# A change to a kernel

A Trainium2 kernel in raw Bass. Each change is traced through the code before it is run; then its result is given, and at the end why.

## The inputs

From the reference program:

~~~python
D_MODEL = 1024
BATCH = 1
SEQ = 1024
DEPTH = 2
HEAD_DIM = 64
N_MIXERS = 4
HEADS_PER_MIXER = D_MODEL // (N_MIXERS * HEAD_DIM)
GROUP_WIDTH = HEADS_PER_MIXER * HEAD_DIM
MIX_WIDTH = N_MIXERS * GROUP_WIDTH
BLOCK = 128
NORM_EPS = 1e-6
MLA_Q_RANK = 192
MLA_KV_RANK = 128
MLA_NOPE = 32
MLA_ROPE = 32
MLA_V = HEAD_DIM
ROPE_BASE = 10000.0
DILATED_PAIRS = ((128, 1), (512, 4), (2048, 16))
DIL_ALIGN = BLOCK * 16
SWA_WINDOW = 128
SWA_KV_HEADS = 2
SWA_GROUP = HEADS_PER_MIXER // SWA_KV_HEADS
N_GROUPS = 4
EXPERTS_PER_GROUP = 8
N_EXPERTS = N_GROUPS * EXPERTS_PER_GROUP
TOP_K = 2
D_EXPERT = 256
EXPERT_BLOCK = 128
IN_SPLITS = (MLA_Q_RANK, MLA_KV_RANK, MLA_ROPE, 3 * GROUP_WIDTH, 3 * GROUP_WIDTH, HEADS_PER_MIXER, GROUP_WIDTH, 2 * SWA_KV_HEADS * HEAD_DIM)
IN_WIDTH = sum(IN_SPLITS)
kernel_name = 'hybrid_headgroup_mla_dilated_fox_swa_hmoe'
_drawn_inputs = setup_inputs
def setup_inputs(seed: int = 0) -> dict:
    key = jax.random.key(seed)
    ks = jax.random.split(key, 20)
    def nrm(k, shape, scale):
        return jax.random.normal(k, shape, jnp.float32) * scale
    def gain(k, shape):
        return 1.0 + 0.02 * jax.random.normal(k, shape, jnp.float32)
    H = HEADS_PER_MIXER
    return {
        'x': nrm(ks[0], (BATCH, SEQ, D_MODEL), 1.0),
        'norm1_g': gain(ks[1], (DEPTH, D_MODEL)),
        'w_in': nrm(ks[2], (DEPTH, D_MODEL, IN_WIDTH), D_MODEL ** -0.5),
        'mla_gcq': gain(ks[3], (DEPTH, MLA_Q_RANK)),
        'mla_gckv': gain(ks[4], (DEPTH, MLA_KV_RANK)),
        'mla_wuq': nrm(ks[5], (DEPTH, MLA_Q_RANK, H * (MLA_NOPE + MLA_ROPE)), MLA_Q_RANK ** -0.5),
        'mla_wukv': nrm(ks[6], (DEPTH, MLA_KV_RANK, H * (MLA_NOPE + MLA_V)), MLA_KV_RANK ** -0.5),
        'qk_gq': gain(ks[7], (DEPTH, N_MIXERS, HEAD_DIM)),
        'qk_gk': gain(ks[8], (DEPTH, N_MIXERS, HEAD_DIM)),
        'fox_bf': 2.0 + 0.5 * jax.random.normal(ks[9], (DEPTH, H), jnp.float32),
        'sink': nrm(ks[10], (DEPTH, H), 0.5),
        'w_o': nrm(ks[11], (DEPTH, MIX_WIDTH, D_MODEL), 0.5 * MIX_WIDTH ** -0.5),
        'norm2_g': gain(ks[12], (DEPTH, D_MODEL)),
        'w_rg': nrm(ks[13], (DEPTH, D_MODEL, N_GROUPS), D_MODEL ** -0.5),
        'b_rg': nrm(ks[14], (DEPTH, N_GROUPS), 0.01),
        'w_re': nrm(ks[15], (DEPTH, D_MODEL, N_EXPERTS), D_MODEL ** -0.5),
        'b_re': nrm(ks[16], (DEPTH, N_EXPERTS), 0.01),
        'w1': nrm(ks[17], (DEPTH, N_EXPERTS, D_MODEL, D_EXPERT), D_MODEL ** -0.5),
        'w3': nrm(ks[18], (DEPTH, N_EXPERTS, D_MODEL, D_EXPERT), D_MODEL ** -0.5),
        'w2': nrm(ks[19], (DEPTH, N_EXPERTS, D_EXPERT, D_MODEL), D_EXPERT ** -0.5),
    }
def setup_inputs(seed=0):
    import zlib
    import numpy as np
    out = dict(_drawn_inputs(seed))
    spreads = {}
    factors = {'norm1_g': 2.763,
     'mla_gcq': 6.918,
     'mla_gckv': 5.742,
     'qk_gq': 3.596,
     'qk_gk': 4.575,
     'sink': 8.0}
    for name, (base, spread) in spreads.items():
        noise = np.random.default_rng([zlib.crc32(name.encode()), seed]).standard_normal(out[name].shape)
        drawn = base * np.exp(spread * noise) if base else spread * noise
        out[name] = jnp.asarray(drawn.astype(out[name].dtype))
    for name, factor in factors.items():
        out[name] = (out[name] * factor).astype(out[name].dtype)
    return out
~~~

## The kernel

This version passes the check below. Parts that the changes do not touch are left out, as marked.

~~~python
import itertools
from contextlib import ExitStack
import concourse.bass as bass
from concourse import mybir
ALU = mybir.AluOpType
ACT = mybir.ActivationFunctionType
AX = mybir.AxisListType
F32 = mybir.dt.float32
I32 = mybir.dt.int32
U32 = mybir.dt.uint32
P = 128
EPS = 1e-6
NEG = -1e30
HD = 64
HEADS = 4
MIXERS = 4
# ... lines 17 to 24 left out
        self.sem, self.per_pass = sem, per_pass
    def at(self, done, k):
        return done * self.per_pass + k
def trunk(nc, ins, consts, scratch, out):
    x_in = ins["x"]
    _, SEQ, D = x_in.shape
    L = ins["w_in"].shape[0]
    NT = SEQ // P
    KT = D // P
    E = ins["w1"].shape[1]
# ... lines 35 to 37 left out
    R = NG + E
# ... lines 39 to 46 left out
    with ctx:
        def sb(name, shape, dt=F32):
            return ctx.enter_context(nc.sbuf_tensor(name, shape, dt))
        def counted(name, per_pass):
            return Signal(ctx.enter_context(nc.semaphore(name)), per_pass)
        r_proj = sb("r_proj", [P, NT * sum(widths)])
        r_win = sb("r_win", [P, KT * W1D])
        r_tile = sb("r_tile", [P, 8 * SEQ])
        bank_pairs = [ctx.enter_context(nc.psum_tensor(f"banks{b}", [P, 1024], F32)) for b in range(4)]
        banks = [bank_pairs[b // 2][:, 512 * (b % 2):512 * (b % 2) + 512] for b in range(8)]
        fixed = sb("fixed", [P, 5 * P + 2 * NT * (NROPE // 2) + 1 + 2 * NT + 2])
        ident, ones, upto, before = (fixed[:, n * P:(n + 1) * P] for n in range(4))
        iota = fixed[:, 4 * P:5 * P]
        after = itertools.accumulate((5 * P, NT * NROPE, 1, 2 * NT, 1, 1))
        cos_sin, pick, targets, key_col, expert_col = (fixed[:, a:b] for a, b in itertools.pairwise(after))
# ... lines 62 to 81 left out
        cum = sb("cum", [P, NT, HEADS])
# ... lines 83 to 89 left out
        s.NT = NT
        s.NG = NG
        s.R = R
# ... lines 93 to 95 left out
        s.r_win = r_win
# ... lines 97 to 107 left out
            def _(sp):
                def load_x(j):
                    sp.dma_start(r_tile[:, j * D:(j + 1) * D], x_f[j * P:(j + 1) * P]).then_inc(
                        project_sems.x[j].sem, 16)
                sp.dma_start(fixed[:, :], consts["fixed"]).then_inc(start_loads.sem, 16)
                load_x(0)
            @block.vector
            def _(dve):
                nc.vector.memset(eps[:, :], EPS)
                nc.vector.memset(gain_raw[:, :], 1.0)
                nc.vector.memset(gain_qk[:, :], 1.0)
                nc.vector.memset(gain_lat[:, :], 1.0)
                nc.vector.memset(junk[:, :], 0.0).then_inc(start_sets.sem, 1)
        s.project_sems = project_sems
        s.D = D
        s.E = E
        s.F = F
        s.PER = PER
        s.SEQ = SEQ
        s.bank_pairs = bank_pairs
# ... lines 128 to 132 left out
        s.before = before
        s.consts = consts
        s.cos_sin = cos_sin
        s.cum = cum
# ... lines 137 to 141 left out
        s.ident = ident
        s.iota = iota
# ... lines 144 to 146 left out
        s.pick = pick
# ... lines 148 to 150 left out
        s.r_proj = r_proj
# ... lines 152 to 175 left out
        for layer in range(L):
# ... lines 177 to 182 left out
            def _(sp):
                for w_in in project_sems.w_in:
                    sp.wait_ge(w_in.sem, 16 * L)
                sp.wait_ge(project_sems.small.sem, project_sems.small.at(L, 0))
class Shared:
    pass
def bcast(ap, shape):
    return ap.to_broadcast(shape)
# ... lines 191 to 218 left out
def load_w_in(sp, s, g, layer, chunks=range(len(CHUNKS))):
# ... lines 220 to 223 left out
    sig = s.counted
    NT = s.NT
# ... lines 226 to 238 left out
    g.mm = sig("projected", 6 * NT)
# ... lines 240 to 257 left out
    half = s.NT // 2
# ... lines 259 to 270 left out
def project(nc, s, g, layer, block):
    P_, NT, KT = P, s.NT, s.KT
    D = s.D
# ... lines 274 to 286 left out
    bk = s.banks
# ... lines 288 to 293 left out
    def blockfn(block):
        @block.sync
        def _(sp):
            if layer == 0:
                load_w_in(sp, s, g, 0, (0,))
                sp.dma_start(x_t[1], s.x_f[P:2 * P]).then_inc(g.x[1].sem, 16)
                load_w_in(sp, s, g, 0, range(1, len(CHUNKS)))
            sp.dma_start(w_l[:, 0:GW], ins["mla_wuq"][layer][0:128]).then_inc(g.wl.sem, 16)
            sp.dma_start(w_l[0:64, GW:2 * GW], ins["mla_wuq"][layer][128:192]).then_inc(g.wl.sem, 16)
            sp.dma_start(w_l[:, 2 * GW:2 * GW + 384], ins["mla_wukv"][layer]).then_inc(g.wl.sem, 16)
            for dst, src in late_tables(s, layer):
                sp.dma_start(dst, src).then_inc(g.late.sem, 16)
            for t in range(NT):
                j = t % 2
                if layer > 0:
                    sp.wait_ge(g.xa.sem, g.xa.at(layer - 1, 4 * (t + 1)))
                    sp.dma_start(s.out_f[t * P:(t + 1) * P], x_t[j]).then_inc(g.xs[j].sem, 16)
                if t + 2 < NT:
                    sp.wait_ge(g.uT.sem, g.uT.at(layer, 2 * (t + 1)))
                    if layer > 0:
                        load_y(sp, s, g, t + 2)
                        sp.wait_ge(g.xs[j].sem, g.xs[j].at(layer - 1, 16 * (t // 2 + 1)))
                    sp.dma_start(x_t[j], (s.x_f if layer == 0 else s.h_dram)[(t + 2) * P:(t + 3) * P]).then_inc(
                        g.x[j].sem, 16)
# ... lines 318 to 325 left out
            def tile(i, j, last):
                t = 2 * i + j
                def chunk(c):
                    n = 6 * j + c
                    b = n % 3
                    if layer == 0 or c < 2:
                        pe.wait_ge(g.w_in[c].sem, g.w_in[c].at(layer, 16))
                    if c == 0:
                        pe.wait_ge(g.uT.sem, g.uT.at(layer, 2 * t + 2))
                    prev = n - 3
                    reads = 7 * (prev // 6) + (prev % 6 + 1) + (1 if prev % 6 >= 4 else 0)
                    if n > 0:
                        pe.wait_ge(g.mo.sem, g.mo.at(layer, 14 * i + reads + 3))
                    for k in range(KT):
                        mm = pe.matmul(bk[b][:, 0:CHUNKS[c]], uT[j][:, k, :], w_ch[c][:, k, :],
                                       start=(k == 0), stop=(k == KT - 1))
                    mm.then_inc(g.mm.sem, 1)
                chunk(0)
                chunk(1)
                if not last:
                    transpose_x(i + (j + 1) // 2, (j + 1) % 2)
                chunk(2)
                chunk(3)
                pe.wait_ge(g.mo.sem, g.mo.at(layer, 7 * t + 4))
                for n, (a, b) in enumerate(((0, 128), (128, 192), (192, 320))):
                    mm = pe.transpose(bk[5][0:b - a, n * P:(n + 1) * P], lat[j][:, a:b], s.ident[:, :])
                mm.then_inc(g.lT.sem, 1)
                chunk(4)
                chunk(5)
                pe.wait_ge(g.lo.sem, g.lo.at(layer, 3 * t + 3))
                pe.wait_ge(g.wl.sem, layer * 48 + 48)
                pe.wait_ge(g.ao.sem, g.ao.at(layer, 4 * t + 1))
                pe.matmul(bk[6][:, 0:GW], latT[j][:, 0, :], w_l[:, 0:GW], start=True, stop=False)
                pe.matmul(bk[6][:, 0:GW], latT[j][0:64, 1, :], w_l[0:64, GW:2 * GW], start=False, stop=True)
                pe.matmul(bk[7][:, 0:384], latT[j][:, 2, :], w_l[:, 2 * GW:2 * GW + 384],
                          start=True, stop=True).then_inc(g.am.sem, 1)
# ... lines 362 to 369 left out
        def _(act):
# ... lines 371 to 384 left out
            def tile(i, j, last):
# ... lines 386 to 408 left out
                nc.scalar.activation(latT_flat[j][:, 192:320], lat[j][:, 192:320], ACT.Square, scale=128 ** -0.5,
                                     accum_out=s.rl[:, j, 0, 1:2]).then_inc(g.l_sq.sem, 1)
                act.wait_ge(g.l_sq.sem, g.l_sq.at(layer, 2 * t + 2))
                nc.scalar.activation(s.rl[:, j, 1, :], s.rl[:, j, 0, :], ACT.Sqrt,
                                     bias=s.eps[:, 0:1]).then_inc(g.l_rt.sem, 1)
# ... lines 414 to 424 left out
                for n in range(3):
                    q = 64 if n == 1 else P
                    nc.scalar.activation(latT[j][0:q, n, :], bk[5][0:q, n * P:(n + 1) * P], ACT.Copy,
                                         scale=s.gain_lat[0:q, n:n + 1]).then_inc(g.lo.sem, 1)
# ... lines 429 to 445 left out
        def _(dve):
# ... lines 447 to 473 left out
            def tile(i, j, last):
                t = 2 * i + j
                if not last:
                    evac_x(i + (j + 1) // 2, (j + 1) % 2)
                if layer > 0 and not (isinstance(i, int) and i == NT // 2 - 1):
                    add_rows(i + 1, j)
                if t > 0:
                    head_scales(g.hrt.at(layer, t), s.rs[:, t - 1, :])
                if last:
                    sum_squares(g.sq.at(layer, 4 * t + 1), s.ssq[:, t, 8:16], sqb[:, 512:1024])
                dve.wait_ge(g.l_rt.sem, g.l_rt.at(layer, t + 1))
                nc.vector.reciprocal(s.rl[:, j, 2, :], s.rl[:, j, 1, :]).then_inc(g.l_r.sem, 1)
                pa = pm[0][:, t, :]
                kva = bk[7][:, 0:384].rearrange("p (h c) -> p h c", h=HEADS)
                ka = pa[:, GW:2 * GW].rearrange("p (h c) -> p h c", h=HEADS)
                if last:
                    head_scales(g.hrt.at(layer, NT), s.rs[:, t, 8:16])
                dve.wait_ge(g.am.sem, g.am.at(layer, t + 1))
                dve.wait_ge(g.l_r.sem, g.l_r.at(layer, t + 1))
                nc.vector.tensor_scalar(pa[:, 0:GW], bk[6][:, 0:GW], s.rl[:, j, 2, 0:1], None,
                                        ALU.mult).then_inc(g.ao.sem, 1)
                nc.vector.tensor_scalar(ka[:, :, 0:NNOPE], kva[:, :, 0:NNOPE], s.rl[:, j, 2, 1:2], None,
                                        ALU.mult).then_inc(g.ao.sem, 1)
                nc.vector.tensor_scalar(pa[:, 2 * GW:3 * GW].rearrange("p (h c) -> p h c", h=HEADS),
                                        kva[:, :, NNOPE:NNOPE + HD], s.rl[:, j, 2, 1:2], None,
                                        ALU.mult).then_inc(g.ao.sem, 1)
                nc.vector.tensor_tensor(ka[:, :, NNOPE:HD],
                                        bcast(lat[j][:, 320:352].unsqueeze(1), [P, HEADS, NROPE]),
                                        bcast(s.ones[:, 0:NROPE].unsqueeze(1), [P, HEADS, NROPE]),
                                        ALU.mult).then_inc(g.ao.sem, 1)
                if not last:
                    sum_squares(g.sq.at(layer, 4 * t + 4), s.ssq[:, t, :], sqb)
# ... lines 506 to 527 left out
        def _(pool):
# ... lines 529 to 534 left out
            def scale(t, m):
# ... lines 536 to 578 left out
MIXER_OF = (1, 0, 2, 3)
# ... lines 580 to 584 left out
        self.qb, self.j = qb, j
        self.kb0 = max(0, qb - 1) if m == 3 else 0
        self.nb = qb + 1 - self.kb0
        self.nk = self.nb * P
        self.bank, self.at = bank, at
class Step:
    def __init__(self, i, pair, k, blocks, last):
        self.i, self.pair, self.k, self.last = i, pair, k, last
# ... lines 593 to 595 left out
        self.items, at = [], 0
        for n, qb in enumerate(blocks):
# ... lines 598 to 602 left out
        self.slot = i % 3
        self.groups = [(g, min(4, at - g)) for g in range(0, at, 4)]
def plan_steps(nt):
    steps = []
    for pair in range(PAIRS):
# ... lines 608 to 614 left out
def plan_ring(steps):
    ring = [("qk", (0, q), "va"[q % 2]) for q in range(4)]
    for st in steps:
# ... lines 618 to 623 left out
    ring.append(("norm", (PAIRS - 1, 1), "a"))
    return ring
def norm_at(st):
    out = []
    if st.k == 0 and st.pair > 0:
        out.append((st.pair - 1, 1))
    if st.k == 2:
# ... lines 631 to 637 stand in the diff
    if st.window:
        return [(st.pair + 1, 2 * st.k + n) for n in range(2)] if st.k < 2 else []
    return [(st.pair + 1, st.k)] if st.k < 4 else []
def attend_signals(s):
    sig = s.counted
    NT = s.NT
    steps = plan_steps(NT)
    ring = plan_ring(steps)
    n = len(steps)
# ... lines 647 to 652 stand in the diff
    g.wo = sig("w_o_loaded", 16)
    g.lg = sig("logits_done", n)
    g.mx = sig("logits_biased", sum(len(st.items) for st in steps))
    g.nf = sig("sink_floors", sum(len(st.items) for st in steps if st.window) // 2)
    g.ex = sig("weights_ready", sum(len(st.items) for st in steps))
    g.tp = sig("ring_filled", len(ring))
    g.ra = sig("ring_emptied_scalar", sum(who == "a" for _, _, who in ring))
    g.rv = sig("ring_emptied_vector", sum(who == "v" for _, _, who in ring))
    g.pv = sig("values_summed", n)
# ... lines 662 to 664 left out
    g.on = sig("heads_normalised", 2 * PAIRS)
    return g
def attend(nc, s, g, layer, block):
    NT, SEQ = s.NT, s.SEQ
    HALF = NT // 2
    bk, pm = s.banks, s.pm
    w = s.r_win
    steps = plan_steps(NT)
    ring = plan_ring(steps)
    ring_at = {(kind, key): n for n, (kind, key, _) in enumerate(ring)}
    def cut(at, n, count):
        return [w[:, at + j * n:at + (j + 1) * n] for j in range(count)]
    qT, kT = cut(2048, 1024, 2), cut(4096, 1024, 2)
    weights = cut(6144, 2048, 3)
    pT = cut(12288, 2048, 2)
    bias = cut(16384, 1024, 2)
    r_s = w[:, 18432:18944]
    small = w[:, 18944:19104].rearrange("p (a x j b) -> p a x j b", a=5, x=2, j=2)
    negmax, floor, den, sinkexp, rden = (small[:, n] for n in range(5))
    causal = s.w_lat[:, 0:SEQ]
    mixT = s.r_tile[:, :].rearrange("p (t k n) -> p k t n", t=NT, k=8)
# ... lines 686 to 691 stand in the diff
        if st.window:
            return bias[st.pair % 2][:, 2 * P * (x.j + 1) - x.nk:2 * P * (x.j + 1)]
        if st.m == 1:
            return dilated[st.pair % 2][x.j][:, SEQ - x.nk:SEQ]
        return causal[:, SEQ - x.nk:SEQ]
    def last_of(pair):
        return sum(st.pair <= pair for st in steps)
    def items_to(i):
        return sum(len(st.items) for st in steps[:i + 1])
    def step_of(pair, qb):
        return next(st for st in steps if st.pair == pair and qb in st.qbs)
    def emptied(n, who):
        return sum(w_ == who for _, _, w_ in ring[:n + 1])
    def wait_bank_empty(eng, n):
        who = ring[n][2]
        sem = g.ra if who == "a" else g.rv
        eng.wait_ge(sem.sem, sem.at(layer, emptied(n, who)))
    def ring_bank(kind, key):
        return bk[4 + ring_at[kind, key] % RING]
# ... lines 711 to 714 left out
    def _(sp):
        sp.wait_ge(gp.mm.sem, gp.mm.at(layer, 6 * NT - 5))
        for h in range(2):
            sp.dma_start(dilated[0][h], s.consts["dilated"][h]).then_inc(g.dil[0].sem, 16)
        sp.wait_ge(gp.mm.sem, gp.mm.at(layer, 6 * NT))
        for h in range(2):
            sp.dma_start(dilated[1][h], s.consts["dilated"][2 + h]).then_inc(g.dil[1].sem, 16)
        sp.wait_ge(gp.am.sem, gp.am.at(layer, NT))
# ... lines 723 to 730 stand in the diff
    @block.tensor
    def _(pe):
        def take(kind, key):
            n = ring_at[kind, key]
            if n >= RING:
                wait_bank_empty(pe, n - RING)
            return bk[4 + n % RING]
        def transpose_heads(pair, q):
# ... lines 739 to 741 left out
            bank = take("qk", (pair, q))
# ... lines 743 to 751 left out
            mm.then_inc(g.tp.sem, 1)
        def sum_fox():
            bank = take("fox", 0)
            pe.wait_ge(g.fxd.sem, g.fxd.at(layer, 3))
            ls = s.fox[:, 1]
            pe.matmul(bank[:, 0:NT * HEADS], s.upto[:, :], ls.rearrange("p t h -> p (t h)"),
                      start=True, stop=False)
            for t in range(NT - 1):
                left = NT - 1 - t
                mm = pe.matmul(bank[:, (t + 1) * HEADS:NT * HEADS], s.ones[:, :],
# ... lines 762 to 776 stand in the diff
            pe.wait_ge(g.rd.sem, g.rd.at(layer, 2 * pair + half + 1))
            for b in range(HALF):
                for j in range(2):
                    qb = HALF * half + b
                    mm = pe.matmul(bank[HD * j:HD * (j + 1), b * P:(b + 1) * P],
                                   bcast(rden[:, pair % 2, j, qb:qb + 1], [P, HD]), s.ident[:, :],
                                   start=True, stop=True)
            mm.then_inc(g.tp.sem, 1)
        def logits(st):
            x = st.pair % 2
            if st.k == 0:
# ... lines 788 to 795 stand in the diff
                two = st.items[2 * n:2 * n + 2]
                at, nk = two[0].kb0 * P, two[0].nk
                for c in range(0, nk, 512):
                    cw = min(512, nk - c)
                    for it in two:
# ... lines 801 to 813 stand in the diff
            ready = sum(it.at < at + count for it in st.items)
            pe.wait_ge(g.ex.sem, g.ex.at(layer, items_to(st.i - 1) + ready))
            bank = take("w", (st.i, n))
            for b in range(count):
                mm = pe.transpose(bank[:, b * P:(b + 1) * P],
                                  weights[st.slot][:, (at + b) * P:(at + b + 1) * P], s.ident[:, :])
            mm.then_inc(g.tp.sem, 1)
        def values(st):
            pe.wait_ge(g.ra.sem, g.ra.at(layer, groups_done(st.i, "a")))
            if len(st.groups) > 1:
                pe.wait_ge(g.rv.sem, g.rv.at(layer, groups_done(st.i, "v")))
            if st.qbs[0] % HALF == 0 and st.i > 0:
                pe.wait_ge(g.on.sem, g.on.at(layer, 2 * st.pair + st.qbs[0] // HALF))
            for n, qb in enumerate(st.qbs):
                two = st.items[2 * n:2 * n + 2]
# ... lines 829 to 836 left out
            mm.then_inc(g.pv.sem, 1)
# ... lines 838 to 845 left out
        for st in steps:
            if st.i + AHEAD < len(steps):
                logits(steps[st.i + AHEAD])
            for n in range(len(st.groups)):
                transpose_weights(st, n)
            if st.i > 0:
# ... lines 852 to 865 stand in the diff
        for q in (1, 3):
            a, half = q // 2, q % 2
            act.wait_ge(g.tp.sem, g.tp.at(layer, q + 1))
            nc.scalar.activation((qT, kT)[a][0][:, 512 * half:512 * half + 512], ring_bank("qk", (0, q)), ACT.Copy,
                                 scale=s.gain_qk[:, MIXERS * a + MIXER_OF[0]:MIXERS * a + MIXER_OF[0] + 1]).then_inc(
                                     g.ra.sem, 1)
        def forget_gates():
# ... lines 873 to 875 left out
            nc.scalar.activation(s.fox[:, 1], s.fox[:, 1], ACT.Exp, scale=-1.0).then_inc(g.fxa.sem, 1)
            act.wait_ge(g.fxa.sem, g.fxa.at(layer, 2))
            nc.scalar.activation(s.fox[:, 2], s.fox[:, 1], ACT.Ln, bias=s.ones[:, 0:1]).then_inc(g.fxa.sem, 1)
        def exponentials(st):
            x = st.pair % 2
            for n, it in enumerate(st.items):
                if st.window:
                    act.wait_ge(g.nf.sem, g.nf.at(layer, (items_to(st.i - 1) - items_to(last_of(5) - 1) + n) // 2 + 1))
                else:
                    act.wait_ge(g.mx.sem, g.mx.at(layer, items_to(st.i - 1) + n + 1))
                p = weights[st.slot][:, it.at * P:(it.at + it.nb) * P]
                top = (floor if st.window else negmax)[:, x, it.j, it.qb:it.qb + 1]
                nc.scalar.activation(p, p, ACT.Exp, bias=top, scale=-1.0,
                                     accum_out=den[:, x, it.j, it.qb:it.qb + 1]).then_inc(g.ex.sem, 1)
        def weights_out(st, n):
            at, count = st.groups[n]
            act.wait_ge(g.tp.sem, g.tp.at(layer, ring_at["w", (st.i, n)] + 1))
# ... lines 893 to 901 left out
        def sink_terms(x, half):
            b = slice(HALF * half, HALF * (half + 1))
            for j in range(2):
                h = 2 * x + j
                ins = nc.scalar.activation(sinkexp[:, x, j, b], floor[:, x, j, b], ACT.Exp,
                                           bias=s.sink_b[:, h:h + 1])
# ... lines 908 to 910 left out
        for st in steps:
# ... lines 912 to 923 left out
    @block.vector
    def _(dve):
        def heads_out(pair, q):
            a, half, m = q // 2, q % 2, MIXER_OF[pair // 2]
            dve.wait_ge(g.tp.sem, g.tp.at(layer, ring_at["qk", (pair, q)] + 1))
            nc.vector.tensor_scalar((qT, kT)[a][pair % 2][:, 512 * half:512 * half + 512],
# ... lines 930 to 943 stand in the diff
                dve.wait_ge(g.win[x].sem, g.win[x].at(layer, 32))
            dve.wait_ge(g.lg.sem, g.lg.at(layer, st.i + 1))
# ... lines 946 to 951 stand in the diff
                    out=weights[st.slot][:, it.at * P:(it.at + it.nb) * P],
                    in0=s.bank_pairs[it.j][:, at:at + it.nk], in1=tab(st, it), scale=1.0, scalar=3e38,
                    op0=ALU.add, op1=ALU.min,
                    accum_out=negmax[:, x, it.j, it.qb:it.qb + 1]).then_inc(g.mx.sem, 1)
                if st.window and it.j == 1:
                    dve.wait_ge(g.mx.sem, g.mx.at(layer, items_to(st.i - 1) + n + 1))
                    nc.vector.scalar_tensor_tensor(
                        out=floor[:, x, :, it.qb], in0=s.sink_b[:, 2 * x:2 * x + 2], scalar=-1.0,
                        in1=negmax[:, x, :, it.qb], op0=ALU.mult, op1=ALU.min).then_inc(g.nf.sem, 1)
        def weights_out(st, n):
            at, count = st.groups[n]
            dve.wait_ge(g.tp.sem, g.tp.at(layer, ring_at["w", (st.i, n)] + 1))
            if st.i >= 2:
                dve.wait_ge(g.pv.sem, g.pv.at(layer, st.i - 1))
            nc.vector.tensor_copy(pT[st.i % 2][:, at * P:(at + count) * P],
                                  ring_bank("w", (st.i, n))[:, 0:count * P]).then_inc(g.rv.sem, 1)
        def invert(pair, half):
            m, x = MIXER_OF[pair // 2], pair % 2
            b = slice(HALF * half, HALF * (half + 1))
            dve.wait_ge(g.ex.sem, g.ex.at(layer, items_to(step_of(pair, HALF * (half + 1) - 1).i)))
            if m == 3:
                dve.wait_ge(g.sk.sem, g.sk.at(layer, 2 * x + half + 1))
                nc.vector.tensor_tensor(den[:, x, :, b], den[:, x, :, b], sinkexp[:, x, :, b],
                                        ALU.add).then_inc(g.sa.sem, 1)
                dve.wait_ge(g.sa.sem, g.sa.at(layer, 2 * x + half + 1))
            nc.vector.reciprocal(rden[:, x, :, b], den[:, x, :, b]).then_inc(g.rd.sem, 1)
        def normalise(pair, half):
            dve.wait_ge(g.pv.sem, g.pv.at(layer, step_of(pair, HALF * (half + 1) - 1).i + 1))
# ... lines 980 to 988 left out
        def last_heads(step):
            if step == 0:
                dve.wait_ge(gp.mo.sem, gp.mo.at(layer, 7 * NT + 3))
                nc.vector.tensor_tensor(s.fox[:, 0], s.fg[:, :, :],
                                        bcast(s.fox_b[:, :].unsqueeze(1), [P, NT, HEADS]),
                                        ALU.add).then_inc(g.fxd.sem, 1)
# ... lines 995 to 997 left out
            elif step == 2:
# ... lines 999 to 1001 left out
                nc.vector.tensor_tensor(s.fox[:, 1], s.fox[:, 1], s.fox[:, 2], ALU.subtract).then_inc(g.fxd.sem, 1)
            elif step == FOX_AT:
                dve.wait_ge(g.tp.sem, g.tp.at(layer, ring_at["fox", 0] + 1))
                nc.vector.tensor_copy(cum, ring_bank("fox", 0)[:, 0:NT * HEADS].rearrange(
                    "p (t h) -> p t h", h=HEADS)).then_inc(g.rv.sem, 1)
# ... lines 1007 to 1009 left out
        for i in range(AHEAD):
            bias_and_max(steps[i])
        for st in steps:
            if st.i + AHEAD < len(steps):
                bias_and_max(steps[st.i + AHEAD])
            for pair, half in norm_at(st):
# ... lines 1016 to 1023 stand in the diff
                normalise(pair, half)
            last_heads(st.i)
# ... lines 1026 to 1030 left out
    with eng.Fori(peeled, n - 1) as i:
        body(i)
    body(n - 1)
# ... lines 1034 to 1040 stand in the diff
        self.pair = col % 3 == 2
# ... lines 1042 to 1056 stand in the diff
    NT, E = s.NT, s.E
    g = Shared()
    g.wr = sig("router_weights_loaded", 32)
# ... lines 1060 to 1078 left out
    g.kr = sig("key_steps", 1)
    g.rk = sig("rank_steps", RANK_STEPS)
    g.rd = sig("ranked_counts_out", 1)
    g.id = sig("expert_numbers_ready", 1)
# ... lines 1083 to 1087 left out
    units = plan_units(E)
# ... lines 1089 to 1095 left out
    g.gx = [sig(f"tokens_gathered{j}", 16 * even[j]) for j in range(2)]
# ... lines 1097 to 1099 left out
    g.to = sig("tokensT_ready", 2 * U)
# ... lines 1101 to 1105 left out
    g.ym = sig("expert_rows_done", U)
# ... lines 1107 to 1115 left out
    g.st = sig("output_stored", 16 * NT)
    return g
def weight_sets(s):
# ... lines 1119 to 1125 stand in the diff
    bk, pairs, ins = s.banks, s.bank_pairs, s.ins
    w = s.r_proj
    units = plan_units(E)
    U = len(units)
# ... lines 1130 to 1135 left out
    at = [12288]
    def take(n, dt=F32):
        at[0] += n
        assert at[0] <= 14848
        return w[:, at[0] - n:at[0]].bitcast(dt)
    w_r = take(KT * R).rearrange("p (k n) -> p k n", k=KT)
    gl, gm, em = (take(8 * NT).rearrange("p (t n) -> p t n", t=NT) for _ in range(3))
    lg, gi, ei = [take(E) for _ in range(2)], [take(8, U32) for _ in range(2)], [take(8, U32) for _ in range(2)]
# ... lines 1144 to 1155 left out
    key_row, keys, above, limits = (take(E) for _ in range(4))
    key, count_of, rank, limit = (take(1) for _ in range(4))
# ... lines 1158 to 1171 left out
    def rows(dram, t):
# ... lines 1173 to 1182 left out
    def load_x(eng, t):
# ... lines 1184 to 1187 left out
        eng.dma_start(x_t[t % 2], rows(src, t)).then_inc(g.x[t % 2].sem, 16)
    with nc.Block() as block:
        @block.sync
        def _(sp):
# ... lines 1192 to 1196 left out
                g.wr.sem, 16)
            if not last_layer:
                load_w_in(sp, s, s.project_sems, layer + 1, range(2))
# ... lines 1200 to 1207 stand in the diff
                        sp.dma_start(w13[c][:, n], ins[name][layer, e].rearrange("(p k) n -> p k n", k=KT)).then_inc(
                            g.w13[c].sem, 16)
                def load_w2(c, e):
                    sp.dma_start(w2[c], ins["w2"][layer, e].rearrange("(k p) n -> p k n", p=P)).then_inc(
                        g.w2[c].sem, 16)
                def following(n):
                    out = []
                    for c in units[n].sets:
                        u = next((u for u in units[n + 1:] if c in u.sets), None)
# ... lines 1217 to 1232 stand in the diff
                    if taken:
                        sp.wait_ge(g.hm.sem, g.hm.at(done, n + 1))
                    for c, e in taken:
                        load_w13(c, e)
                    if left:
                        sp.wait_ge(g.ym.sem, g.ym.at(done, n))
                    for c, e in left:
# ... lines 1240 to 1246 stand in the diff
                        wait_alone(sp, s, w_in.sem, w_in.at(done, 32))
                for j in range(2):
# ... lines 1249 to 1253 left out
            else:
                for t in range(NT):
                    for k in range(2):
                        sp.dma_start(yg[t][k], rows(s.y_dram, k * NT + t)).then_inc(g.yg[t].sem, 16)
                for t in range(NT):
                    sp.wait_ge(g.ad.sem, 2 * (t + 1))
                    sp.dma_start(rows(s.out_f, t), h_t[t]).then_inc(g.st.sem, 16)
                sp.wait_ge(g.st.sem, 16 * NT)
        @block.gpsimd
        def _(pool):
            pool.wait_ge(g.h.sem, g.h.at(layer, NT))
            for j in range(2):
                nc.gpsimd.memset(xg[j], 0.0).then_inc(g.xz.sem, 1)
            wait_alone(pool, s, g.hs.sem, g.hs.at(layer, 16 * NT))
            wait_alone(pool, s, g.xz.sem, 2 * (layer + 1))
            def gather(n):
                col = units[n].col
                nc.gpsimd.indirect_dma_start(
                    out=xg[n % 2], out_offset=None, in_=s.h_dram,
                    in_offset=bass.IndirectOffsetOnAxis(ap=slot_rows[:, col:col + 1], axis=0),
                    bounds_check=NT * P - 1, oob_is_err=False).then_inc(g.gx[n % 2].sem, 16)
            def scatter(n):
                col = E + units[n].col
                nc.gpsimd.indirect_dma_start(
                    out=s.y_dram, out_offset=bass.IndirectOffsetOnAxis(ap=slot_rows[:, col:col + 1], axis=0),
                    in_=y_t[n % 2], in_offset=None,
                    bounds_check=2 * NT * P - 1, oob_is_err=False).then_inc(g.ys[n % 2].sem, 16)
            with passes(pool):
                done = count(pool)
                wait_alone(pool, s, g.ix.sem, g.ix.at(done, 1) + layer)
                for n in range(U + 4):
                    if 2 <= n < U:
                        wait_alone(pool, s, g.xt.sem, g.xt.at(done, n - 1))
                    if n < U:
                        gather(n)
                    if n >= 4:
                        wait_alone(pool, s, g.ya.sem, g.ya.at(done, n - 3))
                        wait_alone(pool, s, g.yv.sem, g.yv.at(done, n - 3))
                        scatter(n - 4)
                next_round(pool)
        @block.tensor
        def _(pe):
# ... lines 1296 to 1459 left out
        def _(act):
# ... lines 1461 to 1463 left out
            def scale(t):
# ... lines 1465 to 1468 left out
                nc.scalar.activation(squares, h_t[t], ACT.Square, scale=D ** -0.5,
                                     accum_out=s.rx[:, t % 2, 0:1]).then_inc(g.sq.sem, 1)
                act.wait_ge(g.sq.sem, g.sq.at(layer, t + 1))
                nc.scalar.activation(s.rx[:, t % 2, 1:2], s.rx[:, t % 2, 0:1], ACT.Sqrt,
                                     bias=s.eps[:, 0:1]).then_inc(g.rt.sem, 1)
# ... lines 1474 to 1481 left out
            with passes(act):
                done = count(act)
                def first_half(n):
                    j, col = n % 2, units[n].col
# ... lines 1486 to 1488 left out
                    nc.scalar.activation(y_t[j][:, 0:512], bk[6][:, :], ACT.Copy,
                                         scale=slot_gates[:, col:col + 1]).then_inc(g.ya.sem, 1)
                act.wait_ge(g.sg.sem, g.sg.at(done, 1) + layer)
                for n in range(U):
                    j, col = n % 2, E + units[n].col
                    act.wait_ge(g.hm.sem, g.hm.at(done, n + 1))
                    nc.scalar.activation(sil[j], bk[2 + j][:, 0:F], ACT.Silu,
                                         scale=slot_gates[:, col:col + 1]).then_inc(g.sl.sem, 1)
# ... lines 1497 to 1504 left out
        def _(dve):
# ... lines 1506 to 1617 left out
            def rows_out(n):
                v.tensor_scalar(row_less, bk[0][:, 0:27], NT * P - SKIP, -float(NT * P), ALU.is_ge,
                                ALU.mult).then_inc(g.row.sem, 1)
                v.tensor_scalar(slot_rows[:, E:E + 27], bk[0][:, 0:27], SKIP, None, ALU.add)
                wait_alone(dve, s, g.row.sem, n)
                v.scalar_tensor_tensor(out=slot_rows[:, 0:27], in0=row_less, scalar=SKIP, in1=bk[0][:, 0:27],
                                       op0=ALU.add, op1=ALU.add).then_inc(g.ix.sem, 1)
            def gates_out():
                for c in range(2):
                    ins = v.tensor_copy(slot_gates[:, E * c:E * c + 27], bk[6][:, E * c:E * c + 27])
                ins.then_inc(g.sg.sem, 1)
            dve.wait_ge(s.project_sems.late.sem, s.project_sems.late.at(layer, 48))
# ... lines 1630 to 1638 stand in the diff
                h_tile(t)
                evac_hT(t)
                choose(t)
# ... lines 1642 to 1650 left out
            v.tensor_copy(ids[0:1, :], bk[4][0:1, 0:E]).then_inc(g.id.sem, 1)
            v.tensor_copy(limits, bk[4][:, 2 * E:3 * E])
            v.tensor_reduce(cnt[0:1, 0:1], bk[4][0:1, E:E + FULL], AX.X, ALU.max).then_inc(g.nr.sem, 1)
            dve.wait_ge(g.nr.sem, g.nr.at(layer, 1))
            v.scalar_tensor_tensor(out=cnt[0:1, 1:2], in0=bk[4][0:1, E + FULL:E + FULL + 1], scalar=2.0,
                                   in1=cnt[0:1, 0:1], op0=ALU.mult, op1=ALU.max).then_inc(g.nr.sem, 1)
            dve.wait_ge(g.nr.sem, g.nr.at(layer, 2))
            v.tensor_scalar(cnti[0:1, :], cnt[0:1, 1:2], float(P - 1), None, ALU.add).then_inc(g.nr.sem, 1)
# ... lines 1659 to 1663 left out
            v.tensor_tensor(slots_t[2 * E:P, :], bk[3][2 * E:P, 0:P], slots_t[2 * E:P, :], ALU.add).then_inc(
# ... lines 1665 to 1668 left out
            with passes(dve):
# ... lines 1670 to 1678 left out
                def second_half(n):
                    j, col = n % 2, units[n].col
# ... lines 1681 to 1708 left out
                for n in range(U):
                    j, col = n % 2, E + units[n].col
# ... lines 1711 to 1731 left out
            if last_layer:
                for t in range(NT):
                    dve.wait_ge(g.yg[t].sem, 32)
                    for k in range(2):
                        v.tensor_tensor(h_t[t], h_t[t], yg[t][k], ALU.add).then_inc(g.ad.sem, 1)
# ... lines 1737 to 1744 left out
def tables(seq, experts_n):
# ... lines 1746 to 1753 left out
    mult = sum(((dist >= 0) & (dist <= w) & (dist % dl == 0)).astype(np.float64)
               for w, dl in ((128, 1), (512, 4), (2048, 16)))
    dilated = [np.where(mult > 0, np.log(np.maximum(mult, 1)) - sl * dist, NEG) for sl in slopes[HEADS:]]
    near = p[:, None] + P - np.arange(2 * P)[None, :]
    window = [np.where((near >= 0) & (near < P), -sl * near, NEG) for sl in slopes[:HEADS]]
    f = np.float32
# ... lines 1760 to 1767 stand in the diff
    return {
        "fixed": np.concatenate([a.astype(f) for a in fixed], 1),
        "causal": np.where(dist >= 0, 0.0, BIG).astype(f),
        "dilated": -np.stack(dilated).astype(f), "window": -np.stack(window).astype(f),
# ... lines 1772 to 1795 left out
~~~

## The check

Each version is built for the chip and then run in the instruction-level simulator with its race detector on. The run must end, and the outputs must be finite and agree with the reference within bounds. A version can fail by a data race, a semaphore race, a deadlock, NaN or inf, wrong values, a read of memory that it has not written, or a refusal by the build. The simulator fills memory that was never written with NaN and refuses most reads of bytes that still belong to an earlier tile.

## Change 1, to the kernel above

~~~diff
--- before.py
+++ after.py
@@ -631,7 +631,7 @@
         out.append((st.pair, 0))
     return out
 def cum_at(st):
-    return [(st.pair + 1, st.k)] if (st.pair + 1) // 2 == 2 and st.k < 2 else []
+    return [(st.pair + 1, st.k // 2, st.k % 2)] if (st.pair + 1) // 2 == 2 and st.k < 4 else []
 def heads_at(st):
     if st.pair + 1 == PAIRS:
         return []
@@ -647,6 +647,8 @@
     g = Shared()
     g.fxd = sig("fox_vector_steps", 3)
     g.fxa = sig("fox_scalar_steps", 3)
+    g.cd = sig("forget_tables_ready", HEADS)
+    g.lw = sig("earlier_keys_biased", sum(it.qb > 0 for st in steps if st.m == 2 for it in st.items))
     g.causal = sig("causal_table_loaded", 16)
     g.dil = [sig(f"dilated_tables_loaded{j}", 32) for j in range(2)]
     g.win = [sig(f"window_tables_loaded{j}", 32) for j in range(2)]
@@ -686,6 +688,8 @@
     s.w_o = s.r_proj[:, 0:8192].rearrange("p (k n) -> p k n", k=8)
     cum = s.cum[:, :, :]
     dilated = [cut(0, 1024, 2), bias]
+    cum_keys = [cut(0, 1024, 2), [s.r_proj[:, 8192 + 1024 * j:9216 + 1024 * j] for j in range(2)]]
+    cum_diag = [bias, [s.r_proj[:, 10240 + 1024 * j:11264 + 1024 * j] for j in range(2)]]
     gp = s.project_sems
     O = bk[7]
     def tab(st, x):
@@ -723,8 +727,8 @@
         sp.dma_start(causal, s.consts["causal"]).then_inc(g.causal.sem, 16)
         sp.wait_ge(g.pv.sem, g.pv.at(layer, last_of(3)))
         sp.dma_start(s.w_o, s.ins["w_o"][layer].rearrange("(k p) n -> p k n", p=P)).then_inc(g.wo.sem, 16)
+        sp.wait_ge(g.mx.sem, g.mx.at(layer, items_to(last_of(4) - 1)))
         for x in range(2):
-            sp.wait_ge(g.lg.sem, g.lg.at(layer, last_of(4 + x)))
             for j in range(2):
                 sp.dma_start(bias[x][:, 2 * P * j:2 * P * (j + 1)], s.consts["window"][2 * x + j]).then_inc(
                     g.win[x].sem, 16)
@@ -762,15 +766,13 @@
                                bcast(ls[:, t:t + 1, :], [P, left, HEADS]),
                                start=False, stop=(t == NT - 2))
             mm.then_inc(g.tp.sem, 1)
-        def spread_cum(pair, half):
-            bank = take("cum", (pair, half))
+        def spread_cum(pair, j, half):
+            bank = take("cum", (pair, j, half))
             pe.wait_ge(g.rv.sem, g.rv.at(layer, emptied(ring_at["fox", 0], "v")))
+            h = 2 * (pair % 2) + j
             for t in range(4):
-                for j in range(2):
-                    h = 2 * (pair % 2) + j
-                    mm = pe.matmul(bank[HD * j:HD * (j + 1), t * P:(t + 1) * P],
-                                   bcast(cum[:, 4 * half + t, h:h + 1], [P, HD]), s.ident[:, :],
-                                   start=True, stop=True)
+                mm = pe.matmul(bank[:, t * P:(t + 1) * P], bcast(cum[:, 4 * half + t, h:h + 1], [P, P]),
+                               s.ident[:, :], start=True, stop=True)
             mm.then_inc(g.tp.sem, 1)
         def spread_norm(pair, half):
             bank = take("norm", (pair, half))
@@ -788,8 +790,6 @@
                 pe.wait_ge(g.rv.sem, g.rv.at(layer, emptied(ring_at["qk", (st.pair, 3)], "v")))
                 if st.i == 0:
                     pe.wait_ge(g.ra.sem, g.ra.at(layer, 2))
-                if st.m == 2:
-                    pe.wait_ge(g.rv.sem, g.rv.at(layer, emptied(ring_at["cum", (st.pair, 1)], "v")))
             if st.i > 0:
                 pe.wait_ge(g.mx.sem, g.mx.at(layer, items_to(st.i - 1)))
             for n, qb in enumerate(st.qbs):
@@ -801,13 +801,7 @@
                         rows = slice(HD * it.j, HD * (it.j + 1))
                         mm = pe.matmul(bk[2 * it.j + it.bank + c // 512][:, 0:cw],
                                        qT[x][rows, qb * P:(qb + 1) * P], kT[x][rows, at + c:at + c + cw],
-                                       start=True, stop=st.m != 2)
-                    if st.m == 2:
-                        for it in two:
-                            rows = slice(HD * it.j, HD * (it.j + 1))
-                            mm = pe.matmul(bk[2 * it.j + it.bank + c // 512][:, 0:cw],
-                                           bcast(s.pick[rows, :], [HD, P]), bias[x][rows, at + c:at + c + cw],
-                                           start=False, stop=True)
+                                       start=True, stop=True)
             mm.then_inc(g.lg.sem, 1)
         def transpose_weights(st, n):
             at, count = st.groups[n]
@@ -852,14 +846,24 @@
                 values(steps[st.i - 1])
             for pair, half in norm_at(st):
                 spread_norm(pair, half)
-            for pair, half in cum_at(st):
-                spread_cum(pair, half)
+            for key in cum_at(st):
+                spread_cum(*key)
             for pair, q in heads_at(st):
                 transpose_heads(pair, q)
             if st.i == FOX_AT:
                 sum_fox()
         values(steps[-1])
         spread_norm(PAIRS - 1, 1)
+    @block.gpsimd
+    def _(pool):
+        pool.wait_ge(g.causal.sem, g.causal.at(layer, 16))
+        for pair in range(4, 6):
+            for j in range(2):
+                pool.wait_ge(g.rv.sem, g.rv.at(layer, emptied(ring_at["cum", (pair, j, 1)], "v")))
+                nc.gpsimd.tensor_tensor(cum_diag[pair % 2][j].rearrange("p (t n) -> p t n", n=P),
+                                        cum_keys[pair % 2][j].rearrange("p (t n) -> p t n", n=P),
+                                        bcast(causal[:, SEQ - P:SEQ].unsqueeze(1), [P, NT, P]),
+                                        ALU.add).then_inc(g.cd.sem, 1)
     @block.scalar
     def _(act):
         act.wait_ge(gp.gq.sem, gp.gq.at(layer, 1))
@@ -930,14 +934,37 @@
                                     ring_bank("qk", (pair, q)),
                                     s.gain_qk[:, MIXERS * a + m:MIXERS * a + m + 1], None,
                                     ALU.mult).then_inc(g.rv.sem, 1)
-        def cum_out(pair, half):
-            dve.wait_ge(g.tp.sem, g.tp.at(layer, ring_at["cum", (pair, half)] + 1))
-            nc.vector.tensor_copy(bias[pair % 2][:, 512 * half:512 * half + 512],
-                                  ring_bank("cum", (pair, half))).then_inc(g.rv.sem, 1)
+        def cum_out(pair, j, half):
+            dve.wait_ge(g.tp.sem, g.tp.at(layer, ring_at["cum", (pair, j, half)] + 1))
+            if j + half == 0:
+                dve.wait_ge(g.pv.sem, g.pv.at(layer, last_of(1)))
+            nc.vector.tensor_copy(cum_keys[pair % 2][j][:, 512 * half:512 * half + 512],
+                                  ring_bank("cum", (pair, j, half))).then_inc(g.rv.sem, 1)
+        def forget_and_max(st):
+            x = st.pair % 2
+            lower = [it for it in st.items if it.qb > 0]
+            for it in lower:
+                at, nk = 512 * it.bank, it.nk - P
+                nc.vector.tensor_tensor_reduce(
+                    out=weights[st.slot][:, it.at * P:it.at * P + nk],
+                    in0=s.bank_pairs[it.j][:, at:at + nk], in1=cum_keys[x][it.j][:, 0:nk], scale=1.0, scalar=3e38,
+                    op0=ALU.add, op1=ALU.min, accum_out=floor[:, x, it.j, it.qb:it.qb + 1]).then_inc(g.lw.sem, 1)
+            if lower:
+                done = sum(it.qb > 0 for sp_ in steps[:st.i + 1] if sp_.m == 2 for it in sp_.items)
+                dve.wait_ge(g.lw.sem, g.lw.at(layer, done))
+            for it in st.items:
+                at, nk = 512 * it.bank, it.nk - P
+                nc.vector.tensor_tensor_reduce(
+                    out=weights[st.slot][:, it.at * P + nk:it.at * P + nk + P],
+                    in0=s.bank_pairs[it.j][:, at + nk:at + nk + P], in1=cum_diag[x][it.j][:, nk:nk + P], scale=1.0,
+                    scalar=floor[:, x, it.j, it.qb:it.qb + 1] if it.qb > 0 else 3e38,
+                    op0=ALU.add, op1=ALU.min, accum_out=negmax[:, x, it.j, it.qb:it.qb + 1]).then_inc(g.mx.sem, 1)
         def bias_and_max(st):
             x = st.pair % 2
             if st.k == 0 and st.m == 0:
                 dve.wait_ge(g.causal.sem, g.causal.at(layer, 16))
+            if st.k == 0 and st.m == 2:
+                dve.wait_ge(g.cd.sem, g.cd.at(layer, 2 * x + 2))
             if st.k == 0 and st.m == 1:
                 dve.wait_ge(g.dil[x].sem, g.dil[x].at(layer, 32))
             if st.k == 0 and st.window:
@@ -946,6 +973,9 @@
             if st.i >= 3:
                 last = ring_at["w", (st.i - 3, len(steps[st.i - 3].groups) - 1)]
                 dve.wait_ge(g.tp.sem, g.tp.at(layer, last + 1))
+            if st.m == 2:
+                forget_and_max(st)
+                return
             for n, it in enumerate(st.items):
                 at = 512 * it.bank
                 nc.vector.tensor_tensor_reduce(
@@ -1016,8 +1046,8 @@
                 invert(pair, half)
             for n in range(1, len(st.groups), 2):
                 weights_out(st, n)
-            for pair, half in cum_at(st):
-                cum_out(pair, half)
+            for key in cum_at(st):
+                cum_out(*key)
             for pair, q in heads_at(st):
                 heads_out(pair, q)
             for pair, half in norm_at(st):
@@ -1034,7 +1064,8 @@
 def first(i):
     return isinstance(i, int) and i == 0
 SKIP = 4096.0
-FULL, AT_ONCE = 18, 2
+FULL, AT_ONCE = 18, 4
+FIRST_KEY = 2.0 ** 18
 class Unit:
     def __init__(self, col, sets):
         self.col, self.sets = col, sets
@@ -1042,15 +1073,16 @@
         self.ranks = [FULL + col // 3 * 2, FULL + col // 3 * 2 + 1] if self.pair else [col // 3 * 2 + col % 3]
 def plan_units(experts_n):
     shared = (experts_n - FULL) // 2
-    cols = [3 * (f // 2) + f % 2 for f in range(FULL)] + [3 * i + 2 for i in range(shared)]
-    units, used = [], [0] * 4
-    for col in sorted(cols):
-        odd = 1 if col <= 3 * shared else 3
-        u = Unit(col, [2, 3] if col % 3 == 2 else [0 if col % 3 == 0 else odd])
+    singles = [3 * (f // 2) + f % 2 for f in range(FULL)]
+    units = [Unit(col, [c]) for c, col in enumerate(singles[:AT_ONCE])]
+    for i in range(shared):
+        units.append(Unit(3 * i + 2, [0, 1]))
+        units += [Unit(singles[AT_ONCE + 2 * i + c], [2 + c]) for c in range(2)]
+    used = [0] * 4
+    for u in units:
         u.use = [used[c] for c in u.sets]
         for c in u.sets:
             used[c] += 1
-        units.append(u)
     return units
 def route_signals(s):
     sig = s.counted
@@ -1119,7 +1151,7 @@
     n = s.KT * 2 * s.F + s.F // P * s.D
     at = s.KT * s.coff[-1] + s.KT * CHUNKS[-1] - 2 * n
     assert at >= s.KT * s.coff[2]
-    return [s.r_proj[:, 15104:15104 + n], s.r_win[:, at:at + n], s.r_win[:, at + n:at + 2 * n], s.r_proj[:, 0:n]]
+    return [s.r_win[:, at:at + n], s.r_win[:, at + n:at + 2 * n], s.r_proj[:, 15104:15104 + n], s.r_proj[:, 0:n]]
 CHOICE_STEPS, PLACE_STEPS, GATE_STEPS, RANK_STEPS = 14, 6, 6, 7
 def route_experts(nc, s, g, layer):
     NT, KT, D, R, NG, E, F = s.NT, s.KT, s.D, s.R, s.NG, s.E, s.F
@@ -1200,8 +1232,6 @@
             with passes(sp):
                 done = count(sp)
                 def expert(rank):
-                    if rank < AT_ONCE:
-                        return rank
                     return sp.value_load(ids[0:1, rank:rank + 1], min_val=0, max_val=E - 1)
                 def load_w13(c, e):
                     for n, name in enumerate(("w1", "w3")):
@@ -1217,16 +1247,12 @@
                         if u:
                             out.append((c, u.ranks[u.sets.index(c)]))
                     return out
-                for n, u in enumerate(units[:3]):
-                    if n == AT_ONCE:
-                        sp.wait_ge(g.id.sem, g.id.at(layer, 1))
-                    experts = [expert(r) for r in u.ranks]
-                    if n == AT_ONCE:
+                for c in range(AT_ONCE):
+                    if c == 3:
                         sp.wait_ge(g.h.sem, g.h.at(layer, NT))
-                        sp.wait_ge(g.gx[0].sem, g.gx[0].at(done, 16))
-                    for c, e in zip(u.sets, experts):
-                        load_w13(c, e)
-                        load_w2(c, e)
+                    load_w13(c, c)
+                    load_w2(c, c)
+                sp.wait_ge(g.id.sem, g.id.at(layer, 1))
                 left = []
                 for n in range(U):
                     taken = [(c, expert(r)) for c, r in following(n)]
@@ -1240,7 +1266,7 @@
                         load_w2(c, e)
                     left = taken
                     if n == U - 2 and not last_layer:
-                        sp.wait_ge(g.ym.sem, g.ym.at(done, 3 * (E - FULL) // 2))
+                        sp.wait_ge(g.ym.sem, g.ym.at(done, n))
                         load_w_in(sp, s, s.project_sems, layer + 1, range(2, len(CHUNKS)))
                 if not last_layer:
                     for w_in in s.project_sems.w_in[2:]:
@@ -1630,9 +1656,11 @@
             v.memset(gl[:, :, NG:8], NEG)
             v.memset(upto_now[1], 0.0)
             v.memset(rank_of, 0.0)
-            v.tensor_scalar(above, s.iota[:, 0:E], float(AT_ONCE), 2.0 ** 20, ALU.is_lt, ALU.mult).then_inc(g.kr.sem, 1)
+            v.tensor_scalar(above, s.iota[:, 0:E], -FIRST_KEY, AT_ONCE * FIRST_KEY, ALU.mult, ALU.add).then_inc(
+                g.kr.sem, 1)
             dve.wait_ge(g.kr.sem, g.kr.at(layer, 1))
-            v.tensor_tensor(key_row, above, s.iota[:, 0:E], ALU.subtract)
+            v.scalar_tensor_tensor(out=key_row, in0=above, scalar=0.0, in1=s.iota[:, 0:E], op0=ALU.max,
+                                   op1=ALU.subtract)
             for j in range(2):
                 v.memset(code[j][:, :, E:2 * E], 0.0)
             for t in range(NT):
@@ -1760,8 +1788,8 @@
     pairs = np.repeat(p[:, None] + P * np.arange(nt)[None, :], 2, 1) - SKIP
     targets = pairs + seq * (np.arange(2 * nt) % 2)[None, :]
     e = np.arange(experts_n)
-    keys = np.where(e < AT_ONCE, 2.0 ** 20, 0) - e
-    copies = np.where(p // experts_n == 1, -2.0 ** 20, np.tile(keys, P // experts_n))
+    keys = np.maximum(AT_ONCE - e, 0) * FIRST_KEY - e
+    copies = np.where(p // experts_n == 1, -FIRST_KEY, np.tile(keys, P // experts_n))
     fixed = [np.eye(P), np.ones((P, P)), p[:, None] <= p[None, :], p[:, None] < p[None, :],
              np.tile(p, (P, 1)), cs.reshape(P, -1), p[:, None] % HD == 0, targets,
              copies[:, None], p[:, None] % experts_n]
~~~

### Trace

1. Hunks in order.
 - `cum_at`: four keys `(pair+1, k//2, k%2)` for k<4 instead of two.
 - Signals: `g.cd` (4 per pass) and `g.lw`.
 - Buffers: `cum_keys[0]` at r_win 0:2048, `cum_keys[1]` at r_proj 8192:10240, `cum_diag[0]` = `bias` (r_win 16384:18432), `cum_diag[1]` at r_proj 10240:12288.
 - sync: window tables wait on `g.mx` through pair 4 instead of `g.lg` per pair.
 - PE: `spread_cum` fills one bank per head and half; the `pick` matmuls and the `cum` wait in `logits` go.
 - New gpsimd body writes `cum_diag`.
 - DVE: `cum_out` per key, new `forget_and_max`, a `cd` wait.
 - Routing: `AT_ONCE` 4, `FIRST_KEY`, new unit order, set list permuted, first loads rewritten, `gx` wait gone, `ym` threshold n, keys changed in DVE and in the tables.

2. Which pairs own the reused bytes? `MIXER_OF = (1, 0, 2, 3)`, so pairs 0,1 are dilated, 2,3 causal, 4,5 fox, 6,7 window. r_win 0:2048 was `dilated[0]` (pair 0) and `bias` was `dilated[1]` (pair 1). The first key of a pair executes `g.pv.at(layer, last_of(1))`. Values need exponentials, which need `mx`, so the table readers of pairs 0 and 1 have finished. Pool writes `bias` only after `rv` for (4,0,1), behind that wait.

3. r_proj 8192:12288: does a live projection sit there? Three 768-wide groups and one 512-wide group give 6144, 6144, 6144 and 4096 columns over eight tiles. If `pm` runs in mixer order, 6144:12288 is `pm[1]`, which only pairs 0 and 1 read, and the same `last_of(1)` wait covers it. The layout line itself is left out; `w_o` at 0:8192 waiting for `last_of(3)` agrees with it. `w_o` stops at 8192, so it does not touch the new tables.

4. Can the window DMA land on live data? It waits `items_to(last_of(4) - 1)` of `mx`, hence every pair 4 item. Pair 5 reads `cum_diag[1]` in r_proj, never `bias`. Both halves of `bias` are therefore dead, and the second wait is not needed.

5. PE spread: lhsT is `[P, P]` of one cum column broadcast, rhs the identity, so result[m, n] = cum[n] on all 128 rows. Four 128-column pieces fill 512 columns, one bank. Each `start=True` clears bits only, and nothing accumulates across pieces. h = 2*(pair%2)+j matches the old head. `sum_fox` is still awaited through `emptied(ring_at["fox", 0], "v")`.

6. Does the longer ring deadlock? PE order is weights, values, norm, cum, heads; DVE consumes weights, cum, heads in that order. The key (4,1,1) is made at pair 3, k=3, the same iteration as head q=3. Logits of pair 4 already need `rv` of `("qk", (pair, 3))` from that iteration. DVE reaches the `cd` wait at pair 4's first `bias_and_max`, after that iteration's `cum_out`, so Pool can be fed. The ring-building lines are left out; they must take keys from `cum_at` whole.

7. Pool body: waits causal at 16 and `rv` of half 1 for each j; DVE increments `rv` in issue order with completion, so both halves are in SBUF. All operands are fp32; they are in SBUF, as GpSimd requires. It adds `causal[:, SEQ-P:SEQ]`, the diagonal mask, to each 128-key block. `cd` reaches 2 after pair 4 and 4 after pair 5; waits are 2x+2 = 2 and 4. The two Pool outputs of a pair are independent of each other.

8. `forget_and_max`, qb=0: no lower part; the diagonal is columns 0:128 with seed 3e38. qb=3: lower keys 0:384 with `cum_keys`, minimum to `floor`; then the diagonal 384:512 seeded by `floor`. qb=7: lower 0:896, diagonal 896:1024. Outputs tile `it.at*P` to `+it.nk` exactly. `lw` totals 2 pairs × 7 × 2 = 28, and `done` equals increments up to the step. The Trainium skill warns that DRAIN does not make a same-engine read-after-write safe; here `dve.wait_ge(g.lw.sem, ...)` separates the `floor` write from its pointer read.

9. Do ACT and PE see the lower part finished? DVE waits `lw` before issuing the diagonal ops whose completion raises `mx`. One `mx` per item in item order is kept, so ACT's `items_to(st.i - 1) + n + 1` still fits, as does PE's reuse of the banks. Sign: the old matmul added cum to the same negated logits, so the sum is unchanged.

10. Is the `scalar` AP legal? The instruction formerly took 3e38 there as a seed. VectorE takes [P, 1] pointer scalars generally; `floor[:, x, j, qb:qb+1]` is fp32 at partition 0. The Trainium skill does not say whether this builder method accepts an AP in that argument. It is a residual risk, not a shown fault. Only one tensor input is PSUM.

11. `floor` in pairs 4,5 then in windows: window writes follow on DVE after `mx` waits; ACT's floor readers belong to windows only. No conflict.

12. Units, E=32: singles 0,1,3,4 use sets 0–3, ranks 0–3. Then seven triples: pair column 3i+2 on sets [0,1], two singles on 2 and 3. 4+21 = 25 units, as before. Each set has 8 uses (9, 7, 7, 9 before, so the omitted counts should come from `units`). Column 2 gives ranks 18,19; column 20 gives 30,31.

13. Do ranks 0–3 equal experts 0–3? Keys are 2^20, 3·2^18−1, 2^19−2, 2^18−3, then −e. DVE computes max(4·2^18 − 2^18·e, 0) − e, equal to the table. Gaps of 2^18 dominate a count of at most 1024 for any weight below 256; the combining line is left out, and 32 would be the natural weight. Values stay below 2^24, exact in fp32. The −2^18 copy remains below all keys under the same bound.

14. Set memory: n = 4096+2048 = 6144. Sets 0,1 are r_win 6944:13088 and 13088:19232 if the window is 8×2404 = 19232 wide; set 2 is r_proj 15104:21248; set 3 is r_proj 0:6144. Set 3 holds `w_o` until h, and `if c == 3: sp.wait_ge(g.h.sem, ...)` guards it. The upper r_win set formerly waited for h and a gather; does routing scratch live there? The printed `take` scratch is in r_proj 12288:14848; the other buffers are left out, so nothing shown conflicts.

15. Reloads: `w13` after `hm`, n+1; `w2` one trip later after `ym`, n. `ids` is read after the `id` wait. At n=23, `ym` ≥ 23 means units 0..22 are done; unit 22 is the last user of sets 0,1, so `load_w_in` over r_win is safe. Waiting h before id reverses the order, but ranking follows all h tiles, so there is no cycle.

16. Weighing: no printed line gives a fault. The riskiest new access is the `floor` pointer seed, closed for ordering by the `lw` wait; next is the early load of r_win's upper set, resting on unseen scratch placement. The forecast is a pass.

Verdict before the run: it passes the check (chance of passing: 75 in 100).

### Result

The version passed the check. It also gave the right result on a Trainium2 chip.

## Why change 1 passed

A near version failed with a data race:

~~~text
RaceCondition: Single-core race (core 0)
WRITE(r_win) without proper synchronization with prior op WRITE(r_win) that updates w2_loaded0 to 128, but this WRITE only waited on w2_loaded0 >= 112. Both are SDMA packets (numbered per (queue, engine) ring, over the whole run, in the order their producers registered them): prior is packets on HWDGE queue of SP (qSPDynamicHW) engines 0,1,2,3,4,5,6,7,8,9,10,11,12,13,14,15 (#127 on engine 0); current is packets on HWDGE queue of SP (qSPDynamicHW) engines 0,1,2,3,4,5,6,7,8,9,10,11,12,13,14,15 (#134 on engine 0): same ring (engine 0), but no packet from #127 up to (not including) #134 carries DM [cut]
[cut]
~~~

From that version to this one:

~~~diff
--- before.py
+++ after.py
@@ -1267,4 +1267,5 @@
                     left = taken
                     if n == U - 2 and not last_layer:
+                        sp.wait_ge(g.ym.sem, g.ym.at(done, n))
                         load_w_in(sp, s, s.project_sems, layer + 1, range(2, len(CHUNKS)))
                 if not last_layer:
~~~

The deciding rule is from the Trainium skill, "Two DMAs through the same engine are not ordered": where the second transfer writes bytes that the first writes, sharing an engine and queue does not order them; making the issuing engine wait for the first transfer's completion, directly or through work that has waited for it, does. The message applies it to a later WRITE into `r_win`.

Sets 0 and 1 now lie in `r_win`, and `units.append(Unit(3 * i + 2, [0, 1]))` makes unit 22 their last user. Set 0 is loaded 8 times, so its last w2 load raises `w2_loaded0` to 8 × 16 = 128. That load is issued at n = 20.

At n = 23 both `taken` and `left` are empty. Without the new line, SP's last `ym` wait is the one at n = 22, value 22, which covers units 0 to 21. Unit 19 is then the last finished user of set 0, and it needs 7 × 16 = 112. These are the message's 112 and 128. The message does not name the overwriting WRITE by source line. The one line that differs stands directly before `load_w_in`, and with it the race is gone, so the WRITE is that of `load_w_in`.

`sp.wait_ge(g.ym.sem, g.ym.at(done, n))` demands 23, so unit 22 is done and its w2 load has landed. The earlier kernel waited for 3 * 14 // 2 = 21; there sets 1 and 2 lay in `r_win` and were last used by units 19 and 20. The near version on a chip: not run.

The trace in hindsight. Step 15 decided it: at n = 23, `ym` ≥ 23 means units 0 to 22 are done, and unit 22 is the last user of sets 0 and 1. Step 12's 8 uses per set match the message's 128. 

The result settles the doubt of step 10: the builder accepts the `floor` slice as `scalar`, and the values are right in the simulator and on the chip. It shows no conflict from the early upper-set load of step 14. Steps 3, 6, 13 and 14 rested partly on left-out lines: the projection layout, the ring construction, the key combination and the scratch placement.

To carry over. When weight sets are reassigned to other buffers or the unit order changes, recompute the last user of each buffer, and check that the DMA reusing it waits for that user's completion count. A trip whose conditional waits are all skipped supplies none.
